# A change to a kernel

A Trainium2 kernel in raw Bass. Each change is traced through the code before it is run; then its result is given, and at the end why.

## The inputs

From the reference program:

~~~python
D_MODEL = 1024
BATCH = 1
SEQ = 256
DEPTH = 2
HEAD_DIM = 64
ROPE_THETA = 10000.0
EPS = 1e-6
Q_BLOCK = 128
A_HEADS = 4
MOBA_BLOCK = 256
MOBA_TOPK = 3
B_HEADS = 8
B_KV_HEADS = 2
WINDOW = 128
C_HEADS = 4
C_HALF = HEAD_DIM // 2
N_BRANCH = 3
D_FF = 2816
CONV_W = 3
A_W = A_HEADS * HEAD_DIM
B_QW = B_HEADS * HEAD_DIM
B_KVW = B_KV_HEADS * HEAD_DIM
C_W = C_HEADS * HEAD_DIM
IN_SIZES = (A_W, A_W, A_W, B_QW, B_KVW, B_KVW, C_W, C_W, C_W, N_BRANCH * D_MODEL)
IN_COLS = sum(IN_SIZES)
SPLIT_POINTS = tuple(np.cumsum(IN_SIZES)[:-1].tolist())
RWKV_HEADS = 8
RWKV_HEAD_DIM = 64
RWKV_WIDTH = RWKV_HEADS * RWKV_HEAD_DIM
DECAY_LORA = 64
AAA_LORA = 64
GATE_LORA = 128
RWKV_GN_EPS = 64e-5
RWKV_COLS = 3 * RWKV_WIDTH + DECAY_LORA + AAA_LORA + GATE_LORA
CONF_WIDTH = 256
CONF_CONV_WIDTH = 31
CONF_COLS = 2 * CONF_WIDTH
SHORT_WIDTH = 256
SHORT_CONV_WIDTH = 3
SHORT_COLS = 3 * SHORT_WIDTH
N_BRANCHES = 3
GATE_COLS = N_BRANCHES * D_MODEL
N_EXPERTS = 8
TOP_K = 2
def setup_inputs(seed=0):
    out = dict(first_inputs(seed))
    for name, value in second_inputs(seed + 1).items():
        if name != "x":
            out[name + "_2"] = value
    return out
def setup_inputs(seed=0):
    import zlib
    import numpy as np
    out = dict(_drawn_inputs(seed))
    spreads = {}
    factors = {'qn_a': 7.883,
     'kn_a': 8.0,
     'qn_b': 8.0,
     'kn_b': 8.0,
     'sinks': 7.046,
     'qn_c': 3.396,
     'kn_c': 3.256,
     'subln': 3.274,
     'conv_b': 4.725,
     'rwkv_w2_2': 8.0,
     'rwkv_a0_2': 5.546,
     'rwkv_k_k_2': 43.535,
     'rwkv_k_a_2': 7.489,
     'rwkv_ln_g_2': 30.483,
     'rwkv_ln_b_2': 29.517,
     'conf_dw_b_2': 5.206,
     'conf_ln_g_2': 21.696,
     'conf_ln_b_2': 23.408}
    for name, (base, spread) in spreads.items():
        noise = np.random.default_rng([zlib.crc32(name.encode()), seed]).standard_normal(out[name].shape)
        drawn = base * np.exp(spread * noise) if base else spread * noise
        out[name] = __import__('jax').numpy.asarray(drawn.astype(out[name].dtype))
    for name, factor in factors.items():
        out[name] = (out[name] * factor).astype(out[name].dtype)
    return out
~~~

## The kernel

This version passes the check below. Parts that the changes do not touch are left out, as marked.

~~~python
from contextlib import ExitStack
import numpy as np
import concourse.bass as bass
from concourse import mybir
F32 = mybir.dt.float32
F32R = mybir.dt.float32r
ALU = mybir.AluOpType
ACT = mybir.ActivationFunctionType
AX = mybir.AxisListType
P = 128
SEQ = 256
TB = SEQ // P
D = 1024
KT = D // P
DEPTH = 2
# ... lines 16 to 19 left out
UNIT = 2048
# ... lines 21 to 36 left out
FFN = 3 * FJ
MIX2_0 = DEPTH * LAYER1
FFN_0 = MIX2_0 + MIX2
# ... lines 40 to 42 left out
RING = 4
# ... lines 44 to 46 left out
SPLIT = 3
# ... lines 48 to 54 left out
BRANCHES = {"b1": [(c, b) for c in range(4) for b in (0, 1, 2)],
            "b2": [(0, 1), (0, 2), (1, 1), (1, 2), (0, 0), (1, 0)] + [(c, b) for c in (2, 3) for b in (1, 2, 0)]}
# ... lines 57 to 87 left out
    def done(self, *key):
        self.now += 1
        self.steps[key] = (self.kind, self.now - self.start)
        return self.sem, 1
# ... lines 92 to 98 left out
    def of(self, *key):
        return self.sem, self._value(*(self.steps.get(key) or self.known.get(key, ("once", 1))))
# ... lines 101 to 115 left out
def emit(nc, known, stream, par_d, cst_d, rows_d, x_d, out_d, n_stages):
    ctx = ExitStack()
    with ctx:
# ... lines 119 to 123 left out
        ring = sb("ring", RING * UNIT)
        ring_at = nc.sbuf_base - 4 * RING * UNIT
        par = sb("par", PAR.size)
        cst = sb("cst", CST.size)
        norm_rows = sb("norm_rows", 2 * D)
        group_rows = sb("group_rows", 2 * 512)
        xres = sb("xres", TB * D)
        xT = sb("xT", KT * SEQ)
        xT_at = nc.sbuf_base - 4 * KT * SEQ
        gates = sb("gates", 24 * SEQ)
        yT = sb("yT", KT * SEQ)
        small = sb("small", 512)
        mh = sb("minus_half", 1)
        Z = sb("Z", 21504)
        z_at = nc.sbuf_base - 4 * 21504
        def rounded(name, at, width, base=None):
            return nc.alloc_sbuf_tensor_at(name, [P, width], F32R, offset=(z_at if base is None else base) + 4 * at)[:, :]
        w_hi, w_lo = rounded("w_hi", 0, SPLIT * UNIT), rounded("w_lo", SPLIT * UNIT, SPLIT * UNIT)
        x_hi, x_lo = (rounded(n, a, KT * SEQ).rearrange("p (k n) -> p k n", k=KT)
                      for n, a in (("x_hi", 13440), ("x_lo", 15488)))
        h_hi, h_lo = (rounded(n, a, 1024).rearrange("p (b c n) -> p b c n", b=2, c=2)
                      for n, a in (("h_hi", 17536), ("h_lo", 18560)))
        in_hi = rounded("in_hi", 17408, 2 * UNIT)
# ... lines 147 to 152 stand in the diff
            return w[:, (n % SPLIT) * UNIT:(n % SPLIT + 1) * UNIT]
        banks = [ctx.enter_context(nc.psum_tensor(f"bank{i}", [P, 512], F32))[:, :] for i in range(8)]
        def pr(name, i=0, n=1):
            a, _ = PAR.at[name]
            return par[:, a + i:a + i + n]
        def ct(name, i=0, n=None):
            a, w = CST.at[name]
            return cst[:, a + i:a + (w if n is None else i + n)]
        small_at = {}
        def sm(name, width):
            if name not in small_at:
                used = sum(w for _, w in small_at.values())
                assert used + width <= 512
                small_at[name] = (used, width)
            a, w = small_at[name]
            return small[:, a:a + w]
        T = steps("matmul_done")
        A = steps("scalar_done")
        V = steps("vector_done")
        G = steps("pool_done")
        s_head = ctx.enter_context(nc.semaphore("head_loaded"))
        s_const = ctx.enter_context(nc.semaphore("const_loaded"))
        s_par = ctx.enter_context(nc.semaphore("par_loaded"))
# ... lines 176 to 179 left out
        s_slot = [ctx.enter_context(nc.semaphore(f"slot{i}_loaded")) for i in range(RING)]
        s_moe_slot = [ctx.enter_context(nc.semaphore(f"moe_slot{i}_loaded")) for i in range(MOE_RING)]
        block = ctx.enter_context(nc.Block())
        def slot(u):
            return ring[:, (u % RING) * UNIT:(u % RING + 1) * UNIT]
        def slot_lo(u):
            return ring_lo[:, (u % RING) * UNIT:(u % RING + 1) * UNIT]
        def loaded(u):
            return s_slot[u % RING], 16 * (u // RING + 1)
        def moe_slot(i):
            return slot(i % MOE_RING)
# ... lines 191 to 207 left out
        def attention_schedule():
            out, gate = [], 0
            for t in range(len(JOBS) + 3):
# ... lines 211 to 221 left out
                elif gate and t % 2 == 0 and 9 + 5 + gate - 1 + 2 < N_IN1:
                    out.append(("split", 9 + 5 + gate - 1 + 2))
# ... lines 224 to 226 left out
        class Filler:
            def __init__(self, half, whole):
                self.half, self.whole, self.pos = half, whole, 0
            def __call__(self, halves):
                for _ in range(halves):
                    n = 7 + self.pos // 2
                    if n < N_IN2:
                        self.half(n, self.pos % 2)
# ... lines 235 to 253 left out
        xk = xT.rearrange("p (k n) -> p k n", k=KT)
# ... lines 255 to 266 left out
        xe_hi, xe_lo = (rounded(n, a, KT * P).rearrange("p (k n) -> p k n", k=KT)
                        for n, a in (("xe_hi", 13440), ("xe_lo", 14464)))
        hT_hi, hT_lo = (rounded(n, a, 512).rearrange("p (b n) -> p b n", b=2) for n, a in (("hT_hi", 15488), ("hT_lo", 16000)))
# ... lines 270 to 307 left out
        def _(sp):
# ... lines 309 to 314 left out
            for u in range(n_main):
                if u >= RING:
                    split = any(f <= u - RING < f + FFN for f in ffn_starts)
                    sp.wait_ge(*(V.of("lo", u - RING) if split else T.of("unit", u - RING)))
                sp.dma_start(slot(u), stream[u]).then_inc(s_slot[u % RING], 16)
# ... lines 320 to 322 left out
            if n_stages == 4:
# ... lines 324 to 327 left out
                def turn(n, peeled, expert, next_expert):
                    where["turn"] = n
                    for i in range(2, FFN + 2):
                        if i < FFN:
                            if i - MOE_RING >= 2:
                                sp.wait_ge(*V.of("moe_lo", i - MOE_RING))
                            elif i == 2:
                                sp.wait_ge(*(T.of("unit", last_unit(2)) if peeled else V.before("moe_lo", FFN - 1)))
# ... lines 336 to 343 left out
                for i in range(2):
                    sp.wait_ge(*T.of("unit", last_unit(i)))
# ... lines 346 to 360 left out
        def _(pe):
# ... lines 362 to 377 left out
            def rows(src, w, first, last):
                wv = w.rearrange("p (c n) -> p c n", c=2)
                for c in range(2):
                    for tb in range(TB):
                        for half in range(2):
                            r = mm(banks[2 * tb + half], src(c)[:, tb * P:(tb + 1) * P],
                                   wv[:, c, half * 512:(half + 1) * 512], start=(first and c == 0),
                                   stop=(last and c == 1))
                return r
            def features_split(bank, w, x):
                for c in range(2):
                    for k in range(KT):
                        at = slice(k * 256 + c * P, k * 256 + (c + 1) * P)
                        for a, b in ((0, 0), (0, 1), (1, 0)):
                            r = mm(bank[:, c * SEQ:(c + 1) * SEQ], w[a][:, at], x[b][:, k, :],
                                   start=(k == 0 and a == b), stop=(k == KT - 1 and a == 1))
                return r
# ... lines 395 to 401 left out
            def ffn_parts(n):
                return (part(w_hi, n), part(w_lo, n)), (x_hi, x_lo)
            def rows_split(j, n):
                for c in range(2):
                    for tb in range(TB):
                        for half in range(2):
                            for a, b in ((h_hi, w_hi), (h_lo, w_hi), (h_hi, w_lo)):
                                r = mm(banks[2 * tb + half], a[:, j % 2, c, tb * P:(tb + 1) * P],
                                       part(b, n)[:, c * D + half * 512:c * D + (half + 1) * 512],
# ... lines 411 to 413 left out
            def project(l, blk, splits, u0, last_ready):
                for n in range(N_PROJ):
                    pe.wait_ge(*loaded(u0 + n))
                k_at = [0, splits[0], splits[0] + splits[1]]
                late = BRANCHES[blk][-1][1]
                for n, (c, b) in enumerate(BRANCHES[blk]):
# ... lines 420 to 424 left out
                    for half in range(2):
                        for k in range(k_at[b], k_at[b] + splits[b]):
                            wv = slot(u0 + k // 2).rearrange("p (c n) -> p c n", c=2)
                            col = (2 * c + half) * P
                            r = mm(bank[:, half * SEQ:(half + 1) * SEQ], wv[:, k % 2, col:col + P], yk[:, k, :],
                                   start=(k == k_at[b]), stop=(k == k_at[b] + splits[b] - 1))
                    r.then_inc(*T.done("branch", blk, l, n))
                for n in range(N_PROJ):
                    T.steps[("unit", u0 + n)] = T.steps[("branch", blk, l, 11)]
            def project_out(l, blk, u0):
                for n in range(N_OUT):
                    u = u0 + n
                    pe.wait_ge(*loaded(u))
                    pe.wait_ge(*V.of("merged", blk, l, 11))
                    at = 8 * BRANCHES[blk][0][1] + 2 * n
                    rows(lambda c: gk[:, at + c, :], slot(u), n == 0, n == N_OUT - 1).then_inc(*T.done("unit", u))
            def block1(l):
                u0 = l * LAYER1
# ... lines 443 to 445 left out
                def unit(n):
                    u = u0 + n
                    pe.wait_ge(*(G if n >= POOL_SPLIT else V).of("lo", u))
                    if n == 0:
                        pe.wait_ge(*V.of("x_lo", "b1", l))
                    if n >= 4:
                        pe.wait_ge(*A.of("in1", l, n - 4))
                    product = tokens_split if n in (2, 8) else features_split
                    product(banks[4 + n % 4], (in_half(n), slot_lo(u)), (x1_hi, x1_lo)).then_inc(*T.done("unit", u))
                for n in range(9):
                    unit(n)
# ... lines 457 to 463 left out
                for i, (c, m) in enumerate(QK_PAIRS):
                    w = m * SEQ
                    ones = "ones64" if c < 9 else "ones32"
                    if i < 5:
                        unit(9 + i)
# ... lines 469 to 476 left out
                for kind, n in SCHED:
                    if kind == "gate":
                        unit(9 + n)
# ... lines 480 to 519 left out
                project(l, "b1", (2, 4, 2), u0 + N_IN1, lambda: pe.wait_ge(*V.of("cnormed", l)))
                project_out(l, "b1", u0 + N_IN1 + N_PROJ)
                turn_wide(wide, "f1", l, [V.of("normed", "f1", l, tb) for tb in range(TB)])
                f0 = u0 + N_IN1 + N_PROJ + N_OUT
                for (kind, j), n in FFN_UNIT.items():
                    u = f0 + n
                    pe.wait_ge(*V.of("lo", u))
                    if n == 0:
                        pe.wait_ge(*V.of("x_lo", "f1", l))
# ... lines 529 to 531 left out
                    else:
                        if j >= 2:
                            pe.wait_ge(*V.of("conv", kind, l, j - 2))
                        r = features_split(banks[4 + 2 * (j % 2) + (kind == "up")], *ffn_parts(n))
                    r.then_inc(*T.done("unit", u))
                    T.same((kind, l, j), ("unit", u))
# ... lines 538 to 544 left out
            def swiglu():
                for (kind, j), n in FFN_UNIT.items():
                    u = FFN_0 + n
                    pe.wait_ge(*V.of("lo", u))
                    if n == 0:
                        pe.wait_ge(*V.of("x_lo", "f2", 0))
# ... lines 551 to 553 left out
                    else:
                        if j >= 2:
                            pe.wait_ge(*V.of("dense_hidden", j - 2))
                        r = features_split(banks[4 + 2 * (j % 2) + (kind == "up")], *ffn_parts(n))
                    r.then_inc(*T.done("unit", u))
                    T.same(("dense_" + kind, j), ("unit", u))
            def rwkv(l, fill, conformer):
# ... lines 561 to 576 left out
                for x, src, ready in ((2, v_, V.of("shift", l, 5)), (0, b_, V.of("bn", l)), (1, k_, V.of("kt", l))):
# ... lines 578 to 671 left out
                        pe.wait_ge(*V.of("us", l, c))
                        for t in range(4):
                            dst, two = banks[3][:, t * P:(t + 1) * P], slice(t * P, (t + 1) * P)
                            mm(dst, tm[ch, 0, p, two], us[ch, two], start=True, stop=False)
                            r = mm(dst, tm[ch, 1, p, two], tm[ch, 2, p, two], start=False, stop=True)
                        r.then_inc(*T.done("s", l, c))
                        for t in range(4):
                            dst = banks[2][ch, t * P:(t + 1) * P]
                            if c:
                                mm(dst, r_[:, t, tc_], state[:, t, :], start=True, stop=False)
                            for x in range(2):
                                d, hv = dst[:, x * HD:(x + 1) * HD], slice(t * P + x * HD, t * P + (x + 1) * HD)
                                mm(d, gram[:, 4 * x + t, 128 + 64 * cc:192 + 64 * cc], us[:, hv], start=(c == 0), stop=False)
                                r = mm(d, gram[:, 4 * x + t, 384 + 64 * cc:448 + 64 * cc], tm[:, 2, p, hv],
                                       start=False, stop=(c == 0 or x == 1))
                        r.then_inc(*T.done("o", l, c))
                for tb in range(TB):
                    r = mm(banks[tb], pg[:, tb * P:(tb + 1) * P], pr(f"g2{l}", 0, 512), start=True, stop=True)
                r.then_inc(*T.done("outgate", l))
            def mixer(l, u0):
                ready = [V.of("final_x", DEPTH - 1) if l == 0 else V.of("x2", 0, tb) for tb in range(TB)]
                turn_wide(xr, "b2", l, ready)
                def half(n, c):
# ... lines 695 to 711 stand in the diff
                    if step == 0:
                        pe.wait_ge(*V.of("confconv", l))
                        pe.wait_ge(*A.of("in2", l, fill.next_unit() - 4))
                    else:
                        pe.wait_ge(*A.of("confsq", l))
                    src = (ctmp, conf)[step]
                    for i in range(2):
                        r = mm(bank[:, step * SEQ:(step + 1) * SEQ], ct("mean256"), src[:, i, :], start=(i == 0),
                               stop=(i == 1))
                    r.then_inc(*T.done(("confmean", "confvar")[step], l))
                    if step:
                        pe.wait_ge(*A.of("confrms", l))
                rwkv(l, fill, conformer)
                fill(99)
                pe.wait_ge(*A.of("confy", l))
                pe.wait_ge(*V.of("shorty", l))
                for n in range(N_IN2 - 4, N_IN2):
                    pe.wait_ge(*A.of("in2", l, n))
                def turn_rwkv():
                    pe.wait_ge(*V.of("gated", l))
                    for t in range(4):
                        for tb in range(TB):
                            r = nc.tensor.transpose(banks[t // 2][:, (t % 2) * SEQ + tb * P:(t % 2) * SEQ + (tb + 1) * P],
# ... lines 735 to 737 left out
                project(l, "b2", (4, 2, 2), u0 + N_IN2, turn_rwkv)
                project_out(l, "b2", u0 + N_IN2 + N_PROJ)
# ... lines 740 to 742 left out
            if n_stages >= 3:
                mixer(0, MIX2_0)
                swiglu()
            if n_stages == 4:
                mixer(1, MIX2_1)
                pe.wait_ge(*A.of("xT", "f2", 1))
                pe.wait_ge(*V.of("xT", "f2", 1))
# ... lines 750 to 769 left out
                def scatter(tb, out):
                    for half in range(2):
                        r = mm(out[half], pickT[:, tb * P:(tb + 1) * P], y_m[:, half * 512:(half + 1) * 512],
                               start=True, stop=True)
                    return r
                def turn(n, peeled):
                    where["turn"] = n
                    def up(kind, j):
# ... lines 778 to 782 left out
                        for k in range(KT):
                            for a, b in ((xe_hi, w_hi), (xe_lo, w_hi), (xe_hi, w_lo)):
                                r = mm(banks[4 + (kind == "up")][:, 0:256], a[:, k, :], part(b, i)[:, k * 256:(k + 1) * 256],
# ... lines 786 to 798 left out
                    def down(j):
# ... lines 800 to 805 left out
                        for c in range(2):
                            for half in range(2):
                                for a, b in ((hT_hi, w_hi), (hT_lo, w_hi), (hT_hi, w_lo)):
                                    r = mm(banks[half], a[:, j % 2, c * P:(c + 1) * P],
                                           part(b, i)[:, c * D + half * 512:c * D + (half + 1) * 512],
# ... lines 811 to 852 left out
        def _(sc):
            act_ = nc.scalar.activation
            def xT_out(tag, l, gain):
                for k in (0, 1, 4, 5):
                    sc.wait_ge(*T.of("turned", tag, l, k | 1))
                    src = banks[k // 2][:, (k % 2) * SEQ:(k % 2 + 1) * SEQ]
                    act_(xk[:, k, :], src, ACT.Copy, scale=pr(gain, k) if gain else 1.0)\
                        .then_inc(*A.done("xT", tag, l))
            def x_hi_out(tag, l, gain, dst=x_hi):
                for k in range(KT):
                    sc.wait_ge(*T.of("turned", tag, l, k | 1))
                    act_(dst[:, k, :], banks[k // 2][:, (k % 2) * SEQ:(k % 2 + 1) * SEQ], ACT.Copy,
                         scale=pr(gain, k) if gain else 1.0).then_inc(*A.done("x_hi", tag, l, k))
            def ffn_split(f0, n):
                sc.wait_ge(*loaded(f0 + n))
                if n >= SPLIT:
                    sc.wait_ge(*T.of("unit", f0 + n - SPLIT))
                act_(part(w_hi, n), slot(f0 + n), ACT.Copy).then_inc(*A.done("hi", f0 + n))
# ... lines 871 to 882 left out
            def block1(l):
                u0 = l * LAYER1
# ... lines 885 to 887 left out
                def split(n):
                    if n < N_IN1:
                        sc.wait_ge(*loaded(u0 + n))
                        if n >= 2:
                            sc.wait_ge(*T.of("unit", u0 + n - 2))
                        act_(in_half(n), slot(u0 + n), ACT.Copy).then_inc(*A.done("hi", u0 + n))
                split(0)
                if l == 0:
                    sc.wait_ge(s_head, 32)
                x_hi_out("b1", l, f"attn_norm{l}", x1_hi)
                split(1)
                sc.wait_ge(*V.of("lamsum", l))
                act_(sm("lamexp", 2), sm("lamsum", 2), ACT.Exp).then_inc(*A.done("lamexp", l))
                def unit(n):
                    u = u0 + n
                    bank = banks[4 + n % 4]
                    sc.wait_ge(*T.of("unit", u))
                    if n == 0 and l:
                        sc.wait_ge(*V.of("merged", "b1", l - 1, 11))
                    if n in (2, 8):
                        c = 0 if n == 2 else 384
                        act_(vtm[:, :, c:c + 256], bank.rearrange("p (b n) -> p b n", b=TB), ACT.Copy)\
                            .then_inc(*A.done("in1", l, n))
                    elif n == 5:
                        act_(qk[:, 8 * SEQ:9 * SEQ], bank[:, 0:SEQ], ACT.Copy).then_inc(*A.done("q8", l))
                        act_(squares[:, 8 * SEQ:9 * SEQ], bank[:, 0:SEQ], ACT.Square).then_inc(*A.done("square", l, 8))
                        act_(msk[:, 0, 0:SEQ], bank[:, SEQ:2 * SEQ], ACT.Copy).then_inc(*A.done("in1", l, n))
                    elif n < 9:
                        c = QK_TILES[2 * n]
                        act_(squares[:, c * SEQ:(c + 2) * SEQ], bank, ACT.Square).then_inc(*A.done("square", l, c + 1))
                        act_(qk[:, c * SEQ:(c + 2) * SEQ], bank, ACT.Copy).then_inc(*A.done("in1", l, n))
                    else:
                        func, scale = (ACT.Copy, 1.0) if n < 14 else (ACT.Exp, -1.0)
                        act_(gk[:, 2 * (n - 9):2 * (n - 9) + 2, :], bank.rearrange("p (b n) -> p b n", b=2), func,
                             scale=scale).then_inc(*A.done("in1", l, n))
                for n in range(9):
                    split(n + 2)
                    unit(n)
                    if n == 7:
                        sc.wait_ge(*T.of("vb", l))
                        act_(vtm[:, :, 256:384], banks[3][:, 0:SEQ].rearrange("p (b n) -> p b n", b=TB), ACT.Copy)\
                            .then_inc(*A.done("vb", l))
                for i, (c, m) in enumerate(QK_PAIRS):
                    if i < 5:
                        split(11 + i)
                        unit(9 + i)
# ... lines 934 to 942 left out
                for kind, n in SCHED:
                    if kind == "gate":
                        unit(9 + n)
                    if kind == "split":
                        split(n)
                    if kind in ("gate", "split"):
# ... lines 949 to 965 left out
                    elif kind == "turn" and br != "c0":
# ... lines 967 to 970 left out
                        act_(probT[:, n % 2, :], banks[2][:, 0:384], ACT.Copy).then_inc(*A.done("probT", l, n))
                    elif kind == "value" and br != "c0" and JOBS[n][3] == 64:
# ... lines 973 to 977 left out
                        act_(yk[:, ot, :], banks[3][:, 0:SEQ], ACT.Copy).then_inc(*A.done("y", l, ot))
# ... lines 979 to 983 left out
                for n in range(2):
                    ffn_split(u0 + N_IN1 + N_PROJ + N_OUT, n)
                rms_sums("f1", l, [V.of("x_out", "b1", l)])
                x_hi_out("f1", l, f"mlp_norm{l}")
                def evacuate(kind, j):
# ... lines 989 to 995 left out
                    if j == 0:
                        sc.wait_ge(*T.of("unit", u0 + N_IN1 + N_PROJ + N_OUT - 1))
# ... lines 998 to 1000 left out
                             ACT.Identity, scale=pr(f"conv_w{l}", 2 * 44 + ch), bias=pr(f"conv_b{l}", ch))\
                            .then_inc(*A.done("tap2", kind, l, j))
                    if kind == "up":
                        sc.wait_ge(*V.of("conv", "gate", l, j))
                        act_(act[:, j % 2, :], flat(cg[:, j % 2, :, :]), ACT.Silu).then_inc(*A.done("silu1", l, j))
                with_splits(u0 + N_IN1 + N_PROJ + N_OUT, evacuate)
            def swiglu():
                def evacuate(kind, j):
                    if kind == "gate":
                        sc.wait_ge(*T.of("dense_gate", j))
                        if j >= 2:
                            sc.wait_ge(*V.of("dense_hidden", j - 2))
                        act_(act[:, j % 2, :], banks[4 + 2 * (j % 2)], ACT.Silu).then_inc(*A.done("dense_silu", j))
                with_splits(FFN_0, evacuate)
            def layer_norm_sums(tag, l, ready):
                for tb in range(TB):
                    sc.wait_ge(*ready[tb])
                    if tb:
                        sc.wait_ge(*A.last())
                    act_(lnjunk, xr[:, tb, :], ACT.Copy, accum_out=sm("lnsum", 2)[:, tb:tb + 1])\
                        .then_inc(*A.done("lnsum", tag, l, tb))
                for tb in range(TB):
                    sc.wait_ge(*V.of("negmean", tag, l))
                    sc.wait_ge(*A.last())
# ... lines 1025 to 1030 stand in the diff
                    bank = banks[4 + n % 4]
                    bv = bank.rearrange("p (b n) -> p b n", b=2)
                    sc.wait_ge(*T.of("unit", u))
                    if n == 0 and l:
                        sc.wait_ge(*T.of("unit", FFN_0 + FFN - 1))
                    if n == 0 and l == 0:
                        sc.wait_ge(*V.of("conv", "up", DEPTH - 1, FJ - 1))
                    if n < 7:
                        for c in range(2):
                            act_(rkv[:, 2 * n + c, :], bank[:, c * SEQ:(c + 1) * SEQ], ACT.Identity,
                                 scale=sm(f"omu{l}", 14)[:, 2 * n + c:2 * n + c + 1]).then_inc(*A.done("unshift", l, n))
                    elif n == 8:
                        act_(conf[:, 2:4, :], bv, ACT.Sigmoid).then_inc(*A.done("in2", l, n))
                    elif n < 12:
                        dst = conf[:, 0:2, :] if n == 7 else short[:, 2 * (n - 9):2 * (n - 9) + 2, :]
                        act_(dst, bv, ACT.Copy).then_inc(*A.done("in2", l, n))
                    else:
# ... lines 1048 to 1053 stand in the diff
                act_(pg, pg, ACT.Sigmoid).then_inc(*A.done("pg", l))
                act_(wa[0:64, :], wa[0:64, :], ACT.Tanh).then_inc(*A.done("tanh", l))
                for x, dst, bias in ((0, t0, f"w0{l}"), (1, aa, f"a0{l}")):
                    sc.wait_ge(*T.of("lora", l, x))
                    for t in range(4):
                        act_(dst[:, t, :], banks[2 * x + t // 2][:, (t % 2) * SEQ:(t % 2 + 1) * SEQ], ACT.Sigmoid,
                             bias=pr(bias, t)).then_inc(*A.done("sig" if x == 0 else "aa", l))
                for t in range(4):
                    act_(t3[:, t, :], k_[:, t, :], ACT.Square, scale=pr(f"k_k{l}", t)).then_inc(*A.done("kksq", l))
                fill(START_FILL[0])
                sc.wait_ge(*V.of("kkms", l))
                act_(flat(t3), flat(t3), ACT.Sqrt).then_inc(*A.done("kknorm", l))
                sc.wait_ge(*V.of("cum", l))
                act_(flat(ep), flat(t1), ACT.Exp, scale=-KAPPA).then_inc(*A.done("ep", l))
                sc.wait_ge(*G.of("cumex", l))
                act_(flat(t2), flat(t2), ACT.Exp, scale=-KAPPA).then_inc(*A.done("ex", l))
                sc.wait_ge(*A.of("ep", l))
                act_(flat(t1), flat(t1), ACT.Exp, scale=KAPPA).then_inc(*A.done("en", l))
                fill(START_FILL[1])
                for n, x in enumerate((2, 2, 0, 0, 1, 1)):
                    sc.wait_ge(*T.of("tm", l, n))
                    act_(tm[:, x, n % 2, :], banks[2 + n % 2], ACT.Copy).then_inc(*A.done("tm", l, n))
                fill(START_FILL[2])
                for p in range(TB):
                    fill(GRAM_FILL)
                    for lv in range(5):
                        for g in range(2):
                            sc.wait_ge(*T.of("lev", l, p, lv, g))
                            act_(flat(lev[:, 4 * g:4 * g + 4, :]), banks[2 * g], ACT.Copy)\
# ... lines 1083 to 1092 left out
                    for cc in range(2):
# ... lines 1094 to 1096 left out
                        act_(xs[ch, :], banks[0][ch, :], ACT.Copy).then_inc(*A.done("xs", l, c))
                        fill(CHUNK_FILL)
                        sc.wait_ge(*T.of("o", l, c))
                        act_(rwo[ch, p, :], banks[2][ch, :], ACT.Copy).then_inc(*A.done("o", l, c))
# ... lines 1101 to 1106 left out
                for t in range(2):
                    act_(yk[:, 2 * t:2 * t + 2, :], banks[t].rearrange("p (b n) -> p b n", b=2), ACT.Copy)\
# ... lines 1109 to 1114 left out
                (x_hi_out if l == 0 else xT_out)("f2", l, None)
# ... lines 1116 to 1118 left out
            if n_stages >= 3:
                mixer(0, MIX2_0)
                swiglu()
                layer_norm_sums("ln2", 0, [V.of("res2", 0, tb) for tb in range(TB)])
            if n_stages == 4:
                mixer(1, MIX2_1)
                for i in range(2):
                    sc.wait_ge(*moe_loaded(i, 0))
                    act_(part(w_hi, i), moe_slot(i), ACT.Copy).then_inc(*A.done("first_hi", i))
# ... lines 1128 to 1132 left out
                for i in range(2):
                    act_(flat(xe_hi[:, 4 * i:4 * i + 4, :]), banks[2 + i], ACT.Copy).then_inc(*A.done("xe0", i))
                def turn(n, peeled):
                    where["turn"] = n
                    order = ffn_order()
                    def hT(j):
# ... lines 1139 to 1143 left out
                        act_(hT_hi[:, j % 2, :], banks[6][:, 0:256], ACT.Copy).then_inc(*A.done("hT", j))
                    if peeled:
                        act_(y_m[:, 0:1], ct("ones", 0, 1), ACT.Copy).then_inc(*A.done("y"))
                    else:
                        sc.wait_ge(*T.before("scattered", 1))
                        sc.wait_ge(*T.before("moe_down", FJ - 1))
                        act_(y_m[:, 0:512], banks[0], ACT.Copy).then_inc(*A.done("y"))
                    for i in range(2, FFN + 2):
                        sc.wait_ge(*(moe_loaded(i, n) if i < FFN else moe_loaded(i - FFN, n + 1)))
                        if i >= SPLIT:
                            sc.wait_ge(*T.of("moe_unit", i - SPLIT))
                        elif not peeled:
                            sc.wait_ge(*T.before("moe_unit", i + FFN - SPLIT))
                        at = i % FFN
                        act_(part(w_hi, at), moe_slot(at), ACT.Copy).then_inc(*A.done("moe_hi", at))
                        kind, j = order[i - 2]
                        if kind == "gate":
# ... lines 1161 to 1168 left out
                            if j == 9:
                                sc.wait_ge(*T.of("pickT"))
                                sc.wait_ge(*T.of("scattered", 1))
                                act_(pickT, banks[7][:, 0:256], ACT.Copy).then_inc(*A.done("pickT"))
                        if (kind, j) == ("down", FJ - 2):
                            sc.wait_ge(*T.of("gather"))
                            for x in range(2):
                                act_(flat(xe_hi[:, 4 * x:4 * x + 4, :]), banks[2 + x], ACT.Copy).then_inc(*A.done("xe", x))
# ... lines 1177 to 1185 left out
                act_(y_m[:, 0:512], banks[0], ACT.Copy).then_inc(*A.done("last_y"))
                layer_norm_sums("ln2", 1, [V.of("res2", 1, tb) for tb in range(TB)])
        @block.vector
        def _(ve):
# ... lines 1190 to 1192 left out
            def xT_out(tag, l, gain):
                for k in (2, 3, 6, 7):
                    ve.wait_ge(*T.of("turned", tag, l, k | 1))
                    src = banks[k // 2][:, (k % 2) * SEQ:(k % 2 + 1) * SEQ]
                    if gain:
                        v.tensor_scalar(xk[:, k, :], src, pr(gain, k), None, ALU.mult).then_inc(*V.done("xT", tag, l))
                    else:
                        v.tensor_copy(xk[:, k, :], src).then_inc(*V.done("xT", tag, l))
            def x_lo_out(tag, l, gain, hi=x_hi, lo=x_lo):
                for k in range(KT):
                    ve.wait_ge(*A.of("x_hi", tag, l, k | 1))
                    v.scalar_tensor_tensor(out=lo[:, k, :], in0=banks[k // 2][:, (k % 2) * SEQ:(k % 2 + 1) * SEQ],
                                           scalar=pr(gain, k) if gain else 1.0, in1=hi[:, k, :].bitcast(F32),
                                           op0=ALU.mult, op1=ALU.subtract).then_inc(*V.done("x_lo", tag, l))
            def ffn_split(f0, n):
                ve.wait_ge(*A.of("hi", f0 + n))
                if n >= SPLIT:
                    ve.wait_ge(*T.of("unit", f0 + n - SPLIT))
                v.tensor_tensor(part(w_lo, n), slot(f0 + n), part(w_hi, n).bitcast(F32), ALU.subtract)\
                    .then_inc(*V.done("lo", f0 + n))
# ... lines 1213 to 1217 left out
            def hidden_parts(h, j, key):
# ... lines 1219 to 1223 left out
                v.tensor_tensor(flat(h_lo[:, j % 2, :, :]), h, flat(h_hi[:, j % 2, :, :]).bitcast(F32), ALU.subtract)\
# ... lines 1225 to 1233 left out
            def residual(tag, l, last):
                ve.wait_ge(*last)
                for tb in range(TB):
                    for half in range(2):
                        d = xr[:, tb, half * 512:(half + 1) * 512]
                        v.tensor_tensor(d, d, banks[2 * tb + half], ALU.add).then_inc(*V.done("x_out", tag, l))
# ... lines 1240 to 1249 left out
            def block1(l):
                u0 = l * LAYER1
# ... lines 1252 to 1257 left out
                def split(n):
                    if n < N_IN1:
                        u = u0 + n
                        ve.wait_ge(*A.of("hi", u))
                        v.tensor_tensor(slot_lo(u), slot(u), in_half(n).bitcast(F32), ALU.subtract).then_inc(*V.done("lo", u))
                split(0)
                ve.wait_ge(*T.of("turned", "b1", l, KT - 1))
                x_lo_out("b1", l, f"attn_norm{l}", x1_hi, x1_lo)
# ... lines 1266 to 1276 left out
                split(1)
                lam_init = 0.8 - 0.6 * float(np.exp(-0.3 * l))
                ve.wait_ge(*A.of("lamexp", l))
                v.scalar_tensor_tensor(out=sm("neglam", 1), in0=sm("lamexp", 2)[:, 1:2], scalar=-lam_init,
                                       in1=sm("lamexp", 2)[:, 0:1], op0=ALU.add, op1=ALU.subtract)\
# ... lines 1282 to 1285 left out
                for n in range(2, POOL_SPLIT):
                    split(n)
# ... lines 1288 to 1319 left out
                for kind, n in SCHED:
                    if kind == "gate":
                        pend.append(n)
                    if kind in ("gate", "split"):
# ... lines 1324 to 1376 left out
                for n in range(2):
                    ffn_split(u0 + N_IN1 + N_PROJ + N_OUT, n)
                residual("b1", l, T.of("unit", u0 + N_IN1 + N_PROJ + N_OUT - 1))
                rms_apply("f1", l)
                x_lo_out("f1", l, f"mlp_norm{l}")
# ... lines 1382 to 1400 left out
                with_splits(u0 + N_IN1 + N_PROJ + N_OUT, evacuate)
# ... lines 1402 to 1410 left out
                        hidden_parts(h, j, (("dense_hidden", j), ("dense_down", j - 2)))
                with_splits(FFN_0, evacuate)
            def layer_norm(tag, l, out_key):
                ve.wait_ge(*A.of("lnsum", tag, l, 1))
                v.tensor_scalar(sm("negmean", 2), sm("lnsum", 2), -1.0 / D, None, ALU.mult).then_inc(*V.done("negmean", tag, l))
                ve.wait_ge(s_norm_rows, 16 * (2 * l + (2 if tag == "ln2" else 1)))
                own()
                for tb in range(TB):
                    v.scalar_tensor_tensor(out=lnx[:, tb, :], in0=xr[:, tb, :], scalar=sm("negmean", 2)[:, tb:tb + 1],
                                           in1=norm_rows[:, 0:D], op0=ALU.add, op1=ALU.mult).then_inc(*V.done("lnx", tag, l))
                ve.wait_ge(*A.of("lnsq", tag, l, 1))
                v.tensor_scalar(sm("ms", 2), sm("lnsq", 2), 1.0 / D, LN_EPS, ALU.mult, ALU.add)\
                    .then_inc(*V.done("lnvar", tag, l))
                ve.wait_ge(*G.of("lnrstd", tag, l))
                own()
                for tb in range(TB):
                    v.scalar_tensor_tensor(out=xr[:, tb, :], in0=lnx[:, tb, :], scalar=sm("rstd", 2)[:, tb:tb + 1],
                                           in1=norm_rows[:, D:2 * D], op0=ALU.mult, op1=ALU.add)\
                        .then_inc(*V.done(out_key, l, tb))
            def mixer(l, u0):
                if l == 0:
                    for i in range(DEPTH):
                        v.tensor_scalar(sm(f"omu{i}", 14), pr(f"mu{i}", 0, 14), -1.0, 1.0, ALU.mult, ALU.add)\
# ... lines 1434 to 1444 stand in the diff
                        v.scalar_tensor_tensor(out=d, in0=banks[4 + n % 4][:, c * SEQ:(c + 1) * SEQ - 1],
                                               scalar=pr(f"mu{l}", 2 * n + c), in1=d, op0=ALU.mult, op1=ALU.add)\
                            .then_inc(*V.done("shift", l, n))
                own()
                for t in range(4):
                    v.tensor_scalar(kk[:, t, :], k_[:, t, :], pr(f"k_k{l}", t), None, ALU.mult).then_inc(*V.done("kkr", l))
                ve.wait_ge(*A.of("sig", l))
                for t in range(4):
                    v.tensor_tensor_scan(t1[:, t, :], ct("reset"), t0[:, t, :], 0.0, ALU.mult, ALU.add)\
                        .then_inc(*V.done("cum", l))
                for i in range(2):
                    ve.wait_ge(*T.of("kksum", l, 1))
                    v.tensor_scalar(flat(t3)[:, i * 512:(i + 1) * 512], banks[i], 1e-24, None, ALU.max)\
                        .then_inc(*V.done("kkms", l))
                ve.wait_ge(*A.of("kknorm", l))
                v.reciprocal(flat(t3), flat(t3)).then_inc(*V.done("kkrn", l))
                own()
                v.tensor_tensor(flat(kk), flat(kk), flat(t3), ALU.mult).then_inc(*V.done("kk", l))
                own()
                ve.wait_ge(*A.of("ex", l))
                v.tensor_tensor(flat(a_), flat(kk), flat(t2), ALU.mult).then_inc(*V.done("at", l))
                v.tensor_tensor(flat(kk), flat(kk), flat(aa), ALU.mult).then_inc(*V.done("ka", l))
                own()
# ... lines 1468 to 1516 left out
                def group_norm_start(tb):
# ... lines 1518 to 1525 left out
                    v.tensor_tensor(og, og, grow(mean, [P, 8, HD], 2), ALU.subtract).then_inc(*V.done("gcent", l))
# ... lines 1527 to 1564 left out
                for p in range(TB):
# ... lines 1566 to 1580 left out
                    for lv in range(5):
# ... lines 1582 to 1593 left out
                        if p == 1:
# ... lines 1595 to 1599 left out
                            if lv == 2:
                                ve.wait_ge(*T.of("confmean", l))
                                v.tensor_tensor(ctmp, ctmp, grow(conf_bank[:, 0:SEQ], [P, 2, SEQ], 1), ALU.subtract)\
# ... lines 1603 to 1634 left out
                merge("b2", l)
# ... lines 1636 to 1638 left out
                ve.wait_ge(*T.of("unit", u0 + MIX2 - 1))
                for tb in range(TB):
                    for half in range(2):
                        d = xr[:, tb, half * 512:(half + 1) * 512]
                        v.scalar_tensor_tensor(out=d, in0=d, scalar=ALPHA, in1=banks[2 * tb + half], op0=ALU.mult,
# ... lines 1644 to 1646 left out
                (x_lo_out if l == 0 else xT_out)("f2", l, None)
            for l in range(min(DEPTH, n_stages)):
                block1(l)
            if n_stages >= 3:
                mixer(0, MIX2_0)
                swiglu()
                ve.wait_ge(*T.of("dense_down", FJ - 1))
                for tb in range(TB):
                    for half in range(2):
                        d = xr[:, tb, half * 512:(half + 1) * 512]
                        v.scalar_tensor_tensor(out=d, in0=d, scalar=ALPHA, in1=banks[2 * tb + half], op0=ALU.mult,
# ... lines 1658 to 1660 left out
            if n_stages == 4:
                mixer(1, MIX2_1)
                for i in range(2):
                    ve.wait_ge(*A.of("first_hi", i))
                    v.tensor_tensor(part(w_lo, i), moe_slot(i), part(w_hi, i).bitcast(F32), ALU.subtract)\
# ... lines 1666 to 1716 left out
                def xe_low(ready, key):
                    for i in range(2):
                        ve.wait_ge(*A.of(ready, i))
                        v.tensor_tensor(flat(xe_lo[:, 4 * i:4 * i + 4, :]), banks[2 + i],
                                        flat(xe_hi[:, 4 * i:4 * i + 4, :]).bitcast(F32), ALU.subtract).then_inc(*V.done(key))
# ... lines 1722 to 1749 left out
                def turn(n, peeled):
                    where["turn"] = n
                    order = ffn_order()
                    def accumulate(tb):
                        ve.wait_ge(*T.of("scattered", tb))
                        for half in range(2):
                            d = moe_acc[:, tb, half * 512:(half + 1) * 512]
                            if peeled:
                                v.memset(d, 0.0).then_inc(*V.done("acc", tb))
                            else:
                                v.tensor_tensor(d, d, banks[2 + half], ALU.add).then_inc(*V.done("acc", tb))
                    def hT(j):
                        ve.wait_ge(*A.of("hT", j))
                        v.tensor_tensor(hT_lo[:, j % 2, :], banks[6][:, 0:256], hT_hi[:, j % 2, :].bitcast(F32), ALU.subtract)\
# ... lines 1764 to 1769 left out
                    for i in range(2, FFN + 2):
                        at = i % FFN
                        ve.wait_ge(*A.of("moe_hi", at))
                        v.tensor_tensor(part(w_lo, at), moe_slot(at), part(w_hi, at).bitcast(F32), ALU.subtract)\
# ... lines 1774 to 1806 left out
                for tb in range(TB):
                    ve.wait_ge(*T.of("last_scattered", tb))
                    for half in range(2):
                        d = moe_acc[:, tb, half * 512:(half + 1) * 512]
                        v.tensor_tensor(d, d, banks[2 + 4 * tb + half], ALU.add).then_inc(*V.done("last_acc", tb))
# ... lines 1812 to 1819 left out
        def _(po):
# ... lines 1821 to 1829 left out
            def block1(l):
# ... lines 1831 to 1844 left out
                def split(n):
                    u = l * LAYER1 + n
                    po.wait_ge(*A.of("hi", u))
                    g.tensor_tensor(slot_lo(u), slot(u), in_half(n).bitcast(F32), ALU.subtract).then_inc(*G.done("lo", u))
                for i in range(len(QK_PAIRS)):
                    if i < 5:
                        split(11 + i)
# ... lines 1852 to 1856 left out
                for kind, n in SCHED:
                    if kind == "gate":
                        gate(n)
                    if kind == "split":
                        split(n)
# ... lines 1862 to 1872 left out
            def mixer(l, u0):
# ... lines 1874 to 1878 left out
                g.tensor_tensor(flat(t2), flat(t1), flat(t0), ALU.subtract).then_inc(*G.done("cumex", l))
# ... lines 1880 to 1913 left out
            if n_stages >= 3:
                mixer(0, MIX2_0)
# ... lines 1916 to 1925 left out
def constants():
# ... lines 1927 to 1933 left out
    for dim in (64, 32):
        half = dim // 2
        rot = np.zeros((P, P), f)
        for m in range(P):
            if m % dim < half:
                rot[m + half, m] = -1.0
            else:
                rot[m - half, m] = 1.0
        c[f"rot{dim}"] = rot
        inv = (f(1.0) / np.power(f(10000.0), np.arange(0, dim, 2, dtype=f) / f(dim))).astype(f)
        ang = np.arange(SEQ, dtype=f)[None, :] * inv[np.arange(P) % half][:, None]
# ... lines 1945 to 1955 left out
    def level(n, lo, hi):
        return ((lo // (2 * n) == hi // (2 * n)) & (lo % (2 * n) < n) & (hi % (2 * n) >= n)).astype(f)
# ... lines 1958 to 1971 left out
def features_units(w):
    return w.reshape(KT, P, -1, 256).transpose(2, 1, 0, 3).reshape(-1, P, UNIT)
def rows_units(w):
    return w.reshape(-1, 2, P, D).transpose(0, 2, 1, 3).reshape(-1, P, UNIT)
HEAD_ORDER = [(h // 2) + 4 * (h % 2) for h in range(8)]
def lay_out(x):
    stream, par = np.empty((N_UNITS, P, UNIT), np.float32), {}
# ... lines 1979 to 2044 left out
~~~

## The check

Each version is built for the chip and then run in the instruction-level simulator with its race detector on. The run must end, and the outputs must be finite and agree with the reference within bounds. A version can fail by a data race, a semaphore race, a deadlock, NaN or inf, wrong values, a read of memory that it has not written, or a refusal by the build. The simulator fills memory that was never written with NaN and refuses most reads of bytes that still belong to an earlier tile.

## Change 1, to the kernel above

~~~diff
--- before.py
+++ after.py
@@ -147,6 +147,7 @@
         ring_lo = rounded("ring_lo", 0, RING * UNIT, ring_at)
         x1_hi, x1_lo = (rounded(n, a, KT * SEQ, base).rearrange("p (k n) -> p k n", k=KT)
                         for n, a, base in (("x1_hi", 0, xT_at), ("x1_lo", 10368, None)))
+        mix_hi = rounded("mix_hi", 6144, SPLIT * UNIT)
         def in_half(n):
             return in_hi[:, (n % 2) * UNIT:(n % 2 + 1) * UNIT]
         def part(w, n):
@@ -695,17 +696,21 @@
                     u = u0 + n
                     if c == 0:
                         pe.wait_ge(*loaded(u))
-                        if n == 0:
-                            pe.wait_ge(*A.of("xT", "b2", l))
-                            pe.wait_ge(*V.of("xT", "b2", l))
                         if n >= 4:
                             pe.wait_ge(*(V.of("shift", l, n - 4) if n - 4 < 7 else A.of("in2", l, n - 4)))
                     r = features(banks[4 + n % 4], slot(u), l, (c,))
                     if c:
                         r.then_inc(*T.done("unit", u))
                 for n in range(7):
-                    for c in range(2):
-                        half(n, c)
+                    pe.wait_ge(*V.of("lo", u0 + n))
+                    if n == 0:
+                        pe.wait_ge(*V.of("x_lo", "b2", l))
+                    if n >= 4:
+                        pe.wait_ge(*V.of("shift", l, n - 4))
+                    features_split(banks[4 + n % 4], (part(mix_hi, n), slot_lo(u0 + n)), (x_hi, x_lo))\
+                        .then_inc(*T.done("unit", u0 + n))
+                pe.wait_ge(*A.of("xT", "b2", l))
+                pe.wait_ge(*V.of("xT", "b2", l))
                 fill = Filler(half, lambda n: None)
                 def conformer(step):
                     bank = banks[4 + fill.next_unit() % 4]
@@ -1025,6 +1030,16 @@
                     act_(lnjunk, xr[:, tb, :], ACT.Square, bias=sm("negmean", 2)[:, tb:tb + 1],
                          accum_out=sm("lnsq", 2)[:, tb:tb + 1]).then_inc(*A.done("lnsq", tag, l, tb))
             def mixer(l, u0):
+                def split(n):
+                    sc.wait_ge(*loaded(u0 + n))
+                    if n >= SPLIT:
+                        sc.wait_ge(*T.of("unit", u0 + n - SPLIT))
+                    act_(part(mix_hi, n), slot(u0 + n), ACT.Copy).then_inc(*A.done("hi", u0 + n))
+                if l == 0:
+                    sc.wait_ge(*T.of("unit", MIX2_0 - 1))
+                for n in range(2):
+                    split(n)
+                x_hi_out("b2", l, None)
                 xT_out("b2", l, None)
                 def unit(n):
                     u = u0 + n
@@ -1048,6 +1063,8 @@
                         act_(gk[:, 2 * (n - 12):2 * (n - 12) + 2, :], bv, ACT.Sigmoid).then_inc(*A.done("in2", l, n))
                 sc.wait_ge(*V.of("omu", l))
                 for n in range(7):
+                    if n + 2 < 7:
+                        split(n + 2)
                     unit(n)
                 fill = Filler(lambda n, c: None, unit)
                 sc.wait_ge(*V.of("shift", l, 6))
@@ -1434,11 +1451,20 @@
                             .then_inc(*V.done("omu", i))
                         v.tensor_scalar(sm(f"oka{i}", 4), pr(f"k_a{i}", 0, 4), -1.0, 1.0, ALU.mult, ALU.add)\
                             .then_inc(*V.done("oka", i))
+                def split(n):
+                    u = u0 + n
+                    ve.wait_ge(*A.of("hi", u))
+                    v.tensor_tensor(slot_lo(u), slot(u), part(mix_hi, n).bitcast(F32), ALU.subtract).then_inc(*V.done("lo", u))
                 own()
                 for buf in (xs, us):
                     v.memset(buf, 0.0).then_inc(*V.done("zeroed"))
+                split(0)
+                x_lo_out("b2", l, None)
                 xT_out("b2", l, None)
+                split(1)
                 for n in range(7):
+                    if n + 2 < 7:
+                        split(n + 2)
                     ve.wait_ge(*A.of("unshift", l, n))
                     for c in range(2):
                         d = rkv[:, 2 * n + c, 1:SEQ]
~~~

### Trace

1. The diff, hunk by hunk.
- Hunk 1: new F32R view `mix_hi`, Z word 6144, width `SPLIT * UNIT` = 6144, so Z words 6144 to 12288. These are the same bytes as `w_lo`.
- Hunk 2 (PE `mixer`): units 0 to 6 use `features_split` on `part(mix_hi, n)`, `slot_lo`, `x_hi`, `x_lo`, banks 4 + n % 4. The two `xT` waits move behind the loop.
- Hunk 3 (ScalarE `mixer`): new `split` writes `mix_hi` and signals A "hi"; for l == 0 a wait on T unit `MIX2_0 - 1`; `x_hi_out("b2")` reads banks 0 to 3 before `xT_out`.
- Hunk 4 (ScalarE): `split(n + 2)` ahead of `unit(n)`.
- Hunk 5 (VectorE `mixer`): `split` writes `slot_lo(u)` in place; `x_lo_out("b2")` before `xT_out`; `split(n + 2)` in the shift loop.

2. Operands. The ScalarE Copy into an F32R view and the VectorE subtract into `slot_lo` have the forms of block1's `split`: SBUF in, SBUF out. `x_lo_out` has one PSUM input and one SBUF input. `features_split` slices `w[a][:, at]` up to 7·256 + 256 = 2048 = UNIT, inside each part. No new allocation is made: `rounded` places the view at an offset in Z.

3. Weight chain, per unit. DMA → `sc.wait_ge(*loaded(u0 + n))` → A "hi" → `ve.wait_ge(*A.of("hi", u))` → V "lo" → `pe.wait_ge(*V.of("lo", u0 + n))`. Parts: n = 0,3,6 use part 0 (6144 to 8192), n = 1,4 part 1, n = 2,5 part 2. Is part 0 rewritten for n = 3 while unit 0 reads it? `T.of("unit", u0 + n - SPLIT)` waits for unit 0's matmuls, which themselves waited for V "lo" of unit 0; both readers are done. For n = 6 the wait is unit 3. The ring refill waits `T.of("unit", u - RING)` for non-FFN units, and that follows the in-place write. Closed by those waits.

4. Deadlock? ScalarE order: split 0, split 1, x_hi, xT, split 2, unit 0, split 3 (needs T unit 0), unit 1, …, split 6 (T unit 3), unit 4. VectorE: split 0, x_lo, xT, split 1, split 2, shift 0, split 3, shift 1, … PE unit 0 needs lo 0 and x_lo; x_hi needs T "turned", issued before unit 0. VectorE split 3 needs A hi 3, which needs T unit 0. PE unit 4 needs shift 0 and lo 4; lo 4 needs hi 4, needing T unit 1 and slot load 4, needing T unit 0. No cycle appears.

5. PSUM banks 0 to 3 now have four readers: ScalarE `x_hi_out` (all k), ScalarE `xT_out` (k = 0,1,4,5, banks 0 and 2), VectorE `x_lo_out` (all k), VectorE `xT_out` (k = 2,3,6,7, banks 1 and 3). `src = banks[k // 2]`, all 128 partitions.
- `x_hi_out` against `x_lo_out`: `ve.wait_ge(*A.of("x_hi", tag, l, k | 1))` lets VectorE read bank k // 2 only after ScalarE has finished both halves of it. Bank 0 is read by VectorE after A x_hi 1, bank 3 after A x_hi 7.
- VectorE `xT_out` reads banks 1 and 3 after its x_lo loop, whose last wait was A x_hi 7; ScalarE no longer touches banks 1 and 3.
- ScalarE `xT_out` re-reads bank 0 (k = 0,1) and bank 2 (k = 4,5) after x_hi 7. Its only waits are `T.of("turned", tag, l, k | 1)`, already met. Does anything order it after VectorE's `x_lo_out` reads of banks 0 and 2? No wait on V "x_lo" stands in `xT_out` or before it in hunk 3.

6. Timing of that pair. VectorE reaches x_lo k = 0 only after `split(0)`, a 2048-element fp32 `tensor_tensor`, and reads bank 2 at k = 4,5 after A x_hi 5. ScalarE does x_hi 6, 7, xT 0, 1, then xT 4, 5 on bank 2. Each of these is a 256-column access; VectorE starts bank 2 no earlier than x_hi 5, and if it lags behind `split(0)` it can be on bank 0 while ScalarE is there. No order exists either way. The Trainium skill, page "PSUM — Partial Sum Buffer", states that any two different engines on one bank and quadrant at once collide, a ScalarE read with a VectorE read included, at disjoint columns too, and that readers then get wrong data. This is an unordered same-bank pair on banks 0 and 2, in both mixers. In the old code ScalarE read only banks 0 and 2 and VectorE only 1 and 3, and the `k | 1` wait exists for the same purpose; the new combination loses that separation.

7. Earlier owners of `mix_hi`, l == 0. The bytes are `w_lo`, read by PE in block1's FFN; `sc.wait_ge(*T.of("unit", MIX2_0 - 1))` follows the last FFN unit, which followed its V "lo". Closed. For l == 1 no such wait is added: `w_lo` is read by the swiglu units up to `FFN_0 + FFN - 1`. ScalarE runs `layer_norm_sums("ln2", 0, ...)` before `mixer(1, ...)`, waiting on V "res2", which follows `ve.wait_ge(*T.of("dense_down", FJ - 1))`. If that is the last FFN unit the chain holds; `FFN_UNIT` is left out.

8. Aliases inside Z. `x_hi` is 13440 to 15488, `x_lo` 15488 to 17536, `mix_hi` 6144 to 12288. The mixer's `rkv`, `xs`, `us`, `lnjunk`, `lnx` offsets are left out, so overlap with `rkv` writes in `unit(n)` or the memsets of `xs` and `us` cannot be tested. `x_hi`/`x_lo` old readers are PE FFN units, covered for l == 0 by the wait of step 7 on ScalarE and, through A "x_hi", on VectorE.

9. Removed waits. `A.of("xT")` and `V.of("xT")` now stand after unit 6 and before `fill`, whose `half` is the first reader of `xk`. `loaded(u)` for n < 7 is replaced by the V "lo" chain. Banks 4 to 7 reuse: unit 4 waits `V.of("shift", l, 0)`, which followed A "unshift" 0; unit 7 via `half` waits shift 3. Later PE writes to banks 0 to 3 come after both xT waits, and V "xT" follows the x_lo reads in VectorE's queue. Closed.

10. Values. hi + lo of weights and activations, three products with `start` on the first and both c halves sequential in one bank; gain None gives scale 1.0, as in the old `xT_out("b2", l, None)`. The result stays close to fp32.

11. Weighing. The weight chain, the slot refill and the deadlock check close. The fault found in the printed lines is the unordered pair of step 6: ScalarE `xT_out` reading banks 0 and 2 against VectorE `x_lo_out` reading the same banks, first met at the start of mixer 0, and unordered on every schedule. The Z aliases of step 8 remain untested. The forecast is a PSUM bank conflict reported as a data race; the doubt is whether read against read is flagged in the run.

Verdict before the run: it fails with a data race (chance of passing: 35 in 100).

### Result

The version failed with a data race.

~~~text
PsumBankConflict: PSUM bank conflict (core 0): Activation READ(bank0) and the earlier DVE READ(bank0) both use PSUM bank 0, partitions 0-31, and nothing orders them: the earlier instruction is DVE instruction #883 and engine Activation is only synchronized with DVE instructions through #874.
Prior Instruction I-17189 : DVE TensorScalarPtr wait:S[scalar_done]>=498 out=[dt.float32r@x_lo_52_set+256:[[2048, 128], [1, 256]]] in=[dt.float32@bank0_set+256:[[512, 128], [1, 256]], 1, dt.float32@x_hi_51_set+256:[[2048, 128], [1, 256]]] op0=AluOpType.mult reverse0=False op1=AluOpType.subtract reverse1=False apply_transpose=False is_tensor_scalar_addr=False is_scalar_tensor_tensor=True is_tensor_tensor_scan=False negate_second_output=False  update:S[vector_done]++1
Current Instruction I-14346 : ACT Activation wait:S[matmul_done]>=310 out=[dt.float32@xT_set:[[2048, 128], [1, 256]]] in=[dt.float32@bank0_set:[[512, 128], [1, 256]], 0, 1, 0] func=ActivationFunctionType.Copy  update:S[scalar_done]++1
~~~

## Trying a fix

Steps 5 and 6 name this pair. The Activation is `xT_out` k = 0 on bank0, waiting only for matmul_done 310; DVE #883 is `x_lo_out` k = 1 (offset +256), while ScalarE knows DVE only through #874. A wait on V "x_lo" between the calls covers banks 0 and 2.

~~~diff
--- before.py
+++ after.py
@@ -1041,4 +1041,5 @@
                     split(n)
                 x_hi_out("b2", l, None)
+                sc.wait_ge(*V.of("x_lo", "b2", l))
                 xT_out("b2", l, None)
                 def unit(n):
~~~

The key holds the last of the eight "x_lo" counts, so every VectorE read of banks 0 and 2 precedes ScalarE's second reads, in both mixers. VectorE's way there needs only hi 0 and the x_hi copies, all issued before the new wait, so no cycle arises. The meanwhile running `xT_out` calls use separate banks. Left-out offsets in Z, the aliases of step 8, could still hide a second fault; that is the main doubt. Chance of passing: 77 in 100.

The patched version passed the check.

The run confirms that the pair was the fault and that no other stops the check; the patched version was not run on a chip. The wait cures it and keeps the whole change. It orders slightly more than the pair needs: on banks 0 and 2 VectorE's `x_lo_out` reads end with k = 5, yet ScalarE waits for k = 7. Calling `xT_out` before `x_hi_out` on ScalarE would also order the pair through A "x_hi", a form not run.

## Why change 1 failed

The rule that decides is the Trainium skill's, "PSUM — Partial Sum Buffer": two engines on one bank and quadrant at once collide, two reads included. Before the change the split of `xT_out` protected these lines: ScalarE read banks 0 and 2, VectorE banks 1 and 3.

On a chip an overlap raises `PSUM_COLLISION` (status 1004) and readers mostly get wrong data; not run on a chip.

The trace in hindsight. Steps 5 and 6 decide the case and hold. The failing run settles the doubt of step 11: the detector flags a ScalarE read against a VectorE read. Step 7 (l == 1, `FFN_UNIT`) and step 8 (Z offsets of `rkv`, `xs`, `us`) rested on left-out lines. The patched version keeps those lines unchanged and the check raised nothing there, which settles them for the simulator only.

To carry over. When a change adds an access to a PSUM bank, list every access of the other engines to the same 32-partition quadrants of that bank, reads included, and find the chain of semaphore waits that orders each pair; a wait on the producing matmul alone does not order two readers against each other.
